# A change to a kernel

A Trainium2 kernel in raw Bass. Each change is traced through the code before it is run; then its result is given, and at the end why.

## The inputs

From the reference program:

~~~python
D_MODEL = 2048
BATCH = 1
SEQ = 256
DEPTH = 1
DIFF_HEADS = 8
DIFF_D = 64
NSA_HEADS = 8
NSA_KV = 2
NSA_GROUP = NSA_HEADS // NSA_KV
NSA_DK = 128
NSA_DV = 128
CMP_LEN = 32
CMP_STRIDE = 16
CMP_HIDDEN = 256
SLC_LEN = 64
SLC_TOPK = 16
WINDOW = 512
N_BUCKETS = 32
MAX_DISTANCE = 128
D_FF = 5632
CONV_W = 3
Q_BLOCK = 128
EPS = 1e-6
NEG = -1e30
FORCE = 1e30
TINY = 1e-30
DIFF_QK = DIFF_HEADS * 2 * DIFF_D
DIFF_V = DIFF_HEADS * 2 * DIFF_D
NSA_Q = NSA_HEADS * NSA_DK
NSA_K = NSA_KV * NSA_DK
NSA_V = NSA_KV * NSA_DV
N_GATES = NSA_HEADS * 3
SPLIT_SIZES = (DIFF_QK, DIFF_QK, DIFF_V, NSA_Q, NSA_K, NSA_V, NSA_K, NSA_V, NSA_K, NSA_V, N_GATES)
IN_COLS = 2 * DIFF_QK + DIFF_V + NSA_Q + 3 * (NSA_K + NSA_V) + N_GATES
MIX_WIDTH = DIFF_HEADS * 2 * DIFF_D + NSA_HEADS * NSA_DV
ATTN_WIDTH = D_MODEL // 2
HEAD_DIM = 64
N_Q_HEADS = ATTN_WIDTH // HEAD_DIM
N_KV_HEADS = 2
GROUP = N_Q_HEADS // N_KV_HEADS
KV_WIDTH = N_KV_HEADS * HEAD_DIM
WINDOW_2 = 128
BLOCK = 128
def setup_inputs(seed=0):
    out = dict(first_inputs(seed))
    for name, value in second_inputs(seed + 1).items():
        if name != "x":
            out[name + "_2"] = value
    return out
def setup_inputs(seed=0):
    import zlib
    import numpy as np
    out = dict(_drawn_inputs(seed))
    spreads = {}
    factors = {'lambda_q2': 8.0,
     'cmp_pos_k': 8.0,
     'conv_b': 5.884,
     'rnn_lb_logits_2': 8.0,
     'rnn_norm_gain_2': 3.908}
    for name, (base, spread) in spreads.items():
        noise = np.random.default_rng([zlib.crc32(name.encode()), seed]).standard_normal(out[name].shape)
        drawn = base * np.exp(spread * noise) if base else spread * noise
        out[name] = __import__('jax').numpy.asarray(drawn.astype(out[name].dtype))
    for name, factor in factors.items():
        out[name] = (out[name] * factor).astype(out[name].dtype)
    return out
~~~

## The kernel

This version passes the check below. Parts that the changes do not touch are left out, as marked.

~~~python
import math
import numpy as np
import concourse.bass as bass
from concourse import mybir
from contextlib import ExitStack
F32 = mybir.dt.float32
F32R = mybir.dt.float32r
I32 = mybir.dt.int32
ALU = mybir.AluOpType
ACT = mybir.ActivationFunctionType
AX = mybir.AxisListType
P = 128
D = 2048
S = 256
TT = S // P
KC = D // P
# ... lines 17 to 20 left out
HN = 8
NKV = 2
GATES = HN * 3
# ... lines 24 to 30 left out
F1 = 5632
# ... lines 32 to 39 left out
STAGES = 8
SPLITS = 4
AHEAD = 3
TILE = 1024
# ... lines 44 to 69 left out
REGION1_TILES = IN1_TILES + 32
# ... lines 71 to 82 left out
DIFF_BANK = (4, 5, 6, 7)
# ... lines 84 to 105 left out
        self.turned = turned
# ... lines 107 to 158 left out
def build(nc, w, out, scratch, roots):
    G = plan()
    ctx = ExitStack()
    sems = {}
    def ev(name):
        if name not in sems:
            sems[name] = ctx.enter_context(nc.semaphore(name))
        return sems[name]
# ... lines 167 to 193 stand in the diff
        KSW = sb("KSW", [P, 4, S], F32, mixer1)
        DV = sb("DV", [P, TT, 1024], F32, mixer1)
        VS = sb("VS", [P, TT, 256], F32, mixer1)
        VWG = sb("VWG", [P, TT, 256 + GATES], F32, mixer1)
        branch_out = sb("branch_out", [P, HN, S], F32, mixer1)
        bias = sb("bias", [P, 16, S], F32, mixer1)
        work = sb("work", [P, 7 * SK], F32, mixer1)
        pcs = sb("pcs", [P, TT, HN, 32], F32, mixer1)
# ... lines 202 to 212 stand in the diff
        probsT = work[:, 3 * SK:7 * SK].rearrange("p (a k) -> p a k", a=4)
        vecs = DV[:, 0, 0:6 * P].rearrange("p (r j) -> p r j", r=6)
# ... lines 215 to 218 left out
        blocks = grow[:, :].rearrange("p (v l g c) -> p v l g c", v=2, l=CMP_LEN, g=NKV)
# ... lines 220 to 222 left out
        pcT = KCV[:, 0:2, :]
        logitsT = KCV[:, 0:2, :].rearrange("p k (t q) -> p k t q", t=TT)
# ... lines 225 to 231 stand in the diff
        IR = sb("IR", [P, TT, 1024], F32, mixer2)
        GR = sb("GR", [P, TT, 1024], F32, mixer2)
        attT = sb("attT", [P, HR * TT, P], F32, mixer2)
        sig_g = sb("sig_g", [P, TT, NW], F32, mixer2)
        sinks = sb("sinks", [P, 2, HA], F32, mixer2)
        mixer2.close()
        QAT = win[:, 0:2048].rearrange("p (c s) -> p c s", c=8)
        KD = win[:, 2048:2560].rearrange("p (v s) -> p v s", v=NKV)
        kdup = win[:, 2560:3072].rearrange("p (t v u d) -> p t v u d", t=TT, v=NKV, u=2)
# ... lines 241 to 252 left out
        def spans_of(e, first=0, heads=HR):
            n = (HR * S) >> e
            at = slice(n // HR * first, n // HR * (first + heads))
# ... lines 256 to 263 stand in the diff
        pre = sb("pre", [P, 4, S + 2], F32, both)
        both.close()
        gT2 = sb("gT2", [P, 32, 2 * S], F32R, ffn)
        ffn.close()
        lowsum = grow[:, 0:4 * S].rearrange("p (a s) -> p a s", a=4)
        post = grow[:, 4 * S:8 * S].rearrange("p (a s) -> p a s", a=4)
        PS = ctx.enter_context(nc.psum_tensor("PS", [P, 8, 512], F32))
# ... lines 271 to 275 left out
        GAIN = {"n1": 0, "n2": 16, "n3": 32, "n4": 48, "attn": 64, "subln": 72, "rnn": 73, "one": 74}
        C_LB = 76
        def gain_of(turn, c):
            if turn == "mix1":
                at = GAIN["subln"] if c < HD else GAIN["one"]
            elif turn == "mix2":
                at = GAIN["attn"] + c if c < 8 else GAIN["rnn"]
            else:
                at = GAIN[turn] + c
            return cols[:, at:at + 1]
        def src_of(turn, t, c):
            if turn == "mix1":
                return DV[:, t, c * P:(c + 1) * P]
            if turn == "mix2":
                return wout[:, t, c * P:(c + 1) * P] if c < 8 else GR[:, t, (c - 8) * P:(c - 7) * P]
            return x[:, t, c * P:(c + 1) * P]
        WT = {"down1a": (w["w_down"][0], 0), "down1b": (w["w_down"][0], 24),
              "out2": (w["w_out_2"][0], 0),
              "down2a": (w["w_down_2"][0], 0), "down2b": (w["w_down_2"][0], 32)}
        UP = {"up1a": (w["w_up"][0], 0, F1, 256), "up1b": (w["w_up"][0], 12 * 256, F1, 256),
              "up2a": (w["w_up_2"][0], 0, 256, 512), "up2b": (w["w_up_2"][0], 8 * 512, 256, 512)}
        PAIRS = {"down1a": 2, "down1b": 0, "out2": 2, "down2a": 2, "down2b": 2}
        def width(name, b):
            return NW
        def used(n):
            return n + SPLITS
        def tok_order(eng, name, tile, take, before, defer, extra, ahead, beside=None):
# ... lines 303 to 393 left out
            def tok(name):
                g = G[name]
                if PAIRS[name]:
                    with sp.Fori(0, PAIRS[name]) as i:
                        for b in range(2):
                            tok_block(name, i, b, i * (2 * g.tiles) + (g.first + b * g.tiles))
                for b in range(2 * PAIRS[name], g.blocks):
                    tok_block(name, None, b, g.first + b * g.tiles)
# ... lines 402 to 448 left out
        def _(pool):
# ... lines 450 to 461 left out
            pool.memset(ones[:, :], 1.0).then_inc(ev("constants_set"), 1)
# ... lines 463 to 490 left out
            pool.wait_ge(ev("actlo_n1"), KC)
# ... lines 492 to 497 left out
            pool.wait_ge(ev("cols"), 1)
# ... lines 499 to 549 left out
        def _(act):
            def first_tile(name, j):
                n = G[name].first
                act.wait_ge(ev("tile_used"), used(n + j - SPLITS + 1))
                act.wait_ge(ev(f"landed{j}"), 16 * (n // STAGES + 1))
                wd = in2_width(j) if name == "in2" else TILE
                nc.scalar.activation(whi[:, j % SPLITS, 0:wd], stage[:, j, 0:wd], ACT.Copy).then_inc(ev("hi_done"), 1)
# ... lines 557 to 581 left out
            def tok(name, dst, before=None, defer=False, beside=None):
                g = G[name]
                junk = PS[:, 4 * (1 - g.turned):4 * (1 - g.turned) + 4, :]
                def tile(i, b, j, n):
                    s = b * g.tiles + j
                    wd = TC * (width(name, b) if i is None else NW)
                    act.wait_ge(ev("tile_used"), used(n - SPLITS + 1))
                    act.wait_ge(ev(f"landed{s % STAGES}"), turn_at(name, i, s))
                    nc.scalar.activation(whi[:, s % SPLITS, 0:wd], stage[:, s % STAGES, 0:wd], ACT.Copy)\
                        .then_inc(ev("hi_done"), 1)
                def take(i, b):
                    col, nb, bank, wd = place(name, i, b)
                    if dst == "squares of sums":
                        act.wait_ge(ev("acc_free"), nb + (g.acc + 3))
                    else:
                        act.wait_ge(ev("tile_used"), used((nb + 1) * g.tiles + g.first))
                    act.wait_ge(ev("begun"), 1)
                    if name in NORMED:
                        for t in range(TT):
                            src = yacc[:, t, span(col, wd)] if dst == "squares of sums" else PS[:, 2 * bank + t, 0:wd]
                            last = nc.scalar.activation(junk[:, 2 * bank + t, :], src, ACT.Square, accum_out=parts[:, t, span(nb, 1)])
                        last.then_inc(ev("part"), 1)
                        return
                    for t in range(TT):
                        last = nc.scalar.activation(dst[:, t, span(col, wd)], PS[:, 4 * g.turned + 2 * bank + t, 0:wd], ACT.Copy)
                    last.then_inc(ev("acc_free"), 1)
                tail = tok_order(act, name, tile, take, before, defer, None, None, beside)
                if tail is not None:
                    return tail
                if name not in NORMED:
                    act.wait_ge(ev("acc_free"), 2 + g.acc + g.blocks)
# ... lines 613 to 623 left out
                    if j < 2:
                        squares_of_x(n, (2 + j,))
                return one_piece
# ... lines 627 to 633 stand in the diff
                gT = gT1 if conv else gT2
                def tiles(i, js):
                    for j in js:
                        act.wait_ge(ev("tile_used"), used(i * FT + (g.first + j - SPLITS + 1)))
                        act.wait_ge(ev(f"landed{j}"), i * 16 + (g.first // STAGES + 1) * 16)
                        nc.scalar.activation(whi[:, j % SPLITS, :], stage[:, j, :], ACT.Copy).then_inc(ev("hi_done"), 1)
                        if beside is not None and isinstance(i, int) and i == 0:
                            beside(j - 4)
                def low_sums(i, s):
                    act.wait_ge(ev("tile_used"), used(i * FT + (g.first + FT)))
                    nc.scalar.activation(lowsum, PS[:, 4 * (s ^ g.turned):4 * (s ^ g.turned) + 4, S:2 * S], ACT.Copy).then_inc(ev("low_out"), 1)
                def first_tap(i):
# ... lines 646 to 648 left out
                    for a in range(4):
                        f = i * 2 + (2 * (g.acc if name == "up1b" else 0) + a % 2 + F1 // P * (a // 2))
                        nc.scalar.activation(post[:, a, :], pre[:, a, 2:2 + S], ACT.Identity,
                                             scale=convT[:, 2, span(f, 1)], bias=convT[:, 3, span(f, 1)])\
# ... lines 653 to 657 left out
                def high_parts(i):
# ... lines 659 to 661 left out
                    nc.scalar.activation(gT[:, span(i * k, k), 0:S], post[:, 0:k, :], ACT.Copy).then_inc(ev("g_hi"), 1)
# ... lines 663 to 697 left out
            for j in range(AHEAD):
                act.wait_ge(ev(f"landed{j}"), 16)
                nc.scalar.activation(whi[:, j, :], stage[:, j, :], ACT.Copy).then_inc(ev("hi_done"), 1)
# ... lines 701 to 703 left out
            def in1_low_sums(k):
                b = 2 * (k % 2)
                act.wait_ge(ev("tile_used"), used(IN1_FIRST[k] + 4))
                nc.scalar.activation(in1_dst(k), PS[:, b:b + 2, S:2 * S], ACT.Copy, scale=in1_root(k)).then_inc(ev("in1_low"), 1)
# ... lines 708 to 720 left out
            def branch_turned(r):
# ... lines 722 to 724 left out
                nc.scalar.activation(probsT[:, r % 2, :], PS[:, 5, 0:SK], ACT.Copy).then_inc(ev("branch_pt_out"), 1)
            def branches_out(h):
                act.wait_ge(ev("branch_pv_mm"), 2 * h + 2)
                nc.scalar.activation(branch_out[:, h, :], PS[:, 6, 0:S], ACT.Copy).then_inc(ev("branch_o"), 1)
            def diff_exp(r):
                act.wait_ge(ev("diff_max"), r + 1)
                for m in range(2):
                    for q, (lo, hi) in enumerate(((0, P), (P, SK))):
                        last = nc.scalar.activation(scores[:, m, lo:hi], scores[:, m, lo:hi], ACT.Exp,
                                                    bias=stat[:, r % 2, 2 * m + q:2 * m + q + 1],
                                                    accum_out=stat[:, r % 2, 4 + 2 * m + q:5 + 2 * m + q])
                last.then_inc(ev("diff_exp"), 1)
            def diff_turned(r):
                act.wait_ge(ev("diff_pt_mm"), r + 1)
                if r < 4:
                    act.wait_ge(ev("branch_pv_mm"), 2 * HN)
                else:
                    act.wait_ge(ev("diff_pv_mm"), r - 3)
                nc.scalar.activation(probsT[:, r % 4, :], PS[:, 6, 0:SK], ACT.Copy).then_inc(ev("diff_pt_out"), 1)
# ... lines 744 to 751 left out
            def compressed_part(v):
                act.wait_ge(ev("cmp_used"), 8 * (v + 1))
                act.wait_ge(ev("blocks_done"), 9)
                nc.scalar.activation(part[:, v, :], PS[:, 7, 0:HID], ACT.Copy).then_inc(ev("part_out"), 1)
# ... lines 756 to 763 left out
            def compressed_turned(k):
                act.wait_ge(ev("pc_mm"), k + 1)
                nc.scalar.activation(pcT[:, k, :], PS[:, 7, S:2 * S], ACT.Copy).then_inc(ev("pc_out"), 1)
            def branch_high(i):
# ... lines 768 to 779 stand in the diff
                    act.wait_ge(ev("part"), b)
                act.wait_ge(ev("tile_used"), used(end + 1))
# ... lines 782 to 785 left out
            for n in range(AHEAD, REGION1_TILES):
                wd = region1_width(n)
                act.wait_ge(ev("tile_used"), used(n - SPLITS + 1))
                act.wait_ge(ev(f"landed{n % STAGES}"), 16 * (n // STAGES + 1))
                nc.scalar.activation(whi[:, n % SPLITS, 0:wd], stage[:, n % STAGES, 0:wd], ACT.Copy).then_inc(ev("hi_done"), 1)
# ... lines 791 to 827 left out
                if n == 38:
                    act.wait_ge(ev("in1_tok"), 4)
                    nc.scalar.activation(gates[:, :, :], VWG[:, :, 256:256 + GATES], ACT.Sigmoid).then_inc(ev("gates_done"), 1)
# ... lines 831 to 874 left out
            def window_turned(s):
# ... lines 876 to 878 left out
                nc.scalar.activation(probsT2[:, s % 2, :], PS[:, 5 + 2 * (s % 2), 0:SK], ACT.Copy).then_inc(ev("pt_out2"), 1)
# ... lines 880 to 903 left out
            def cross_out():
                act.wait_ge(ev("level_mm"), 8)
                nc.scalar.activation(crossT, PS[:, 5:7, :].rearrange("p a (h t) -> p (a h) t", t=P), ACT.Copy).then_inc(ev("cross_out"), 1)
# ... lines 907 to 913 left out
            for n in range(FIRST["in2"], IN2_TILES + AHEAD):
                wd = in2_width(n)
                act.wait_ge(ev("tile_used"), used(G["in2"].first + n - SPLITS + 1))
                act.wait_ge(ev(f"landed{n % STAGES}"), 16 * ((G["in2"].first + n) // STAGES + 1))
                nc.scalar.activation(whi[:, n % SPLITS, 0:wd], stage[:, n % STAGES, 0:wd], ACT.Copy).then_inc(ev("hi_done"), 1)
# ... lines 919 to 961 left out
        def _(dve):
# ... lines 963 to 967 left out
            def tok(name, add, before=None, extra=None, beside=None):
                g = G[name]
                def tile(i, b, j, n):
                    s = b * g.tiles + j
                    wd = TC * (width(name, b) if i is None else NW)
                    dve.wait_ge(ev("hi_done"), n + 1)
                    nc.vector.tensor_tensor(wlo[:, s % SPLITS, 0:wd], stage[:, s % STAGES, 0:wd],
                                            whi[:, s % SPLITS, 0:wd].bitcast(F32), ALU.subtract).then_inc(ev("lo_done"), 1)
                def take(i, b):
                    col, nb, bank, wd = place(name, i, b)
                    if add:
                        dve.wait_ge(ev("tile_used"), used((nb + 1) * g.tiles + g.first))
                        for t in range(TT):
                            last = nc.vector.tensor_tensor(yacc[:, t, span(col, wd)], PS[:, 4 * g.turned + 2 * bank + t, 0:wd],
                                                           yacc[:, t, span(col, wd)], ALU.add)
                        last.then_inc(ev("acc_free"), 1)
                    dve.wait_ge(ev("grow_in"), 16 * (NORMED[name] + 1))
                    dve.wait_ge(ev("part"), nb + (5 * NORMED[name] + 1))
                    for t in range(TT):
                        src = yacc[:, t, span(col, wd)] if add else PS[:, 2 * bank + t, 0:wd]
                        last = nc.vector.tensor_tensor(yacc[:, t, span(col, wd)], src, grow[:, span(col, wd)], ALU.mult)
                    if not add:
                        last.then_inc(ev("acc_free"), 1)
                tok_order(dve, name, tile, take if name in NORMED else None, before, False, extra, None, beside)
            def feat(name, conv, before=None, beside=None):
                g = G[name]
                gT = gT1 if conv else gT2
                def tiles(i, js):
                    for j in js:
                        dve.wait_ge(ev("hi_done"), i * FT + (g.first + j + 1))
                        nc.vector.tensor_tensor(wlo[:, j % SPLITS, :], stage[:, j, :], whi[:, j % SPLITS, :].bitcast(F32),
                                                ALU.subtract).then_inc(ev("lo_done"), 1)
                        if beside is not None and isinstance(i, int) and i == 0:
                            beside(j - 4)
                def join(i, s):
                    dve.wait_ge(ev("low_out"), i + (g.acc + 1))
                    to = pre[:, :, 2:2 + S] if conv else lowsum
                    nc.vector.tensor_tensor(to, PS[:, 4 * (s ^ g.turned):4 * (s ^ g.turned) + 4, 0:S], lowsum, ALU.add).then_inc(ev("pre_done"), 1)
# ... lines 1006 to 1030 left out
                def low_parts(i):
                    k = 2 if conv else 4
                    dve.wait_ge(ev("g_hi"), i + (g.acc + 1))
                    nc.vector.tensor_tensor(gT[:, span(i * k, k), S:2 * S], post[:, 0:k, :],
                                            gT[:, span(i * k, k), 0:S].bitcast(F32), ALU.subtract).then_inc(ev("g_lo"), 1)
# ... lines 1036 to 1074 left out
                    if j == 1:
                        root_of_x(k, n)
                return beside_tiles
# ... lines 1078 to 1085 stand in the diff
                me(nc.vector.tensor_reduce(small[:, 22:24], parts[:, :, 0:3], AX.X, ALU.add))
                me(nc.vector.tensor_scalar(small[:, 22:24], small[:, 22:24], 1.0 / D, EPS, ALU.mult, ALU.add))
            def last_part(name, add, t, nxt=None):
# ... lines 1089 to 1113 left out
            def passage(name, add, nxt, turn):
# ... lines 1115 to 1140 left out
            dve.sem_inc(ev("lo_done"), STAGES)
# ... lines 1142 to 1150 left out
            nc.vector.memset(cols[:, 74:75], 1.0).then_inc(ev("gains"), 1)
            split_turned("n1", range(8))
            for j in range(AHEAD):
                dve.wait_ge(ev("hi_done"), j + 1)
                nc.vector.tensor_tensor(wlo[:, j, :], stage[:, j, :], whi[:, j, :].bitcast(F32), ALU.subtract).then_inc(ev("lo_done"), 1)
                if j < 2:
                    split_turned("n1", range(8 + 4 * j, 12 + 4 * j))
            def other_vectors():
# ... lines 1159 to 1161 left out
                nc.vector.tensor_copy(posT[:, :, :], PS[:, 7, 128:192].rearrange("p (v l) -> p v l", v=2)).then_inc(ev("cols"), 1)
            def lambdas():
                dve.wait_ge(ev("lam_in"), 64)
                dve.wait_ge(ev("cols"), 1)
# ... lines 1166 to 1224 left out
            def diff_front(r):
                dve.wait_ge(ev("diff_log_mm"), r + 1)
                if r == 0:
                    dve.wait_ge(ev("branch_pt_mm"), 2 * HN)
                else:
                    dve.wait_ge(ev("diff_probs"), r)
                nm = stat[:, r % 2, 0:4].rearrange("p (m q) -> p m q", q=2)
# ... lines 1232 to 1236 left out
            def diff_weigh(r):
                dve.wait_ge(ev("diff_exp"), r + 1)
                st = stat[:, r % 2, :]
# ... lines 1240 to 1260 left out
                    o = DV[:, t, 4 * k * P:(4 * k + 4) * P].rearrange("p (h d) -> p h d", h=4)
                    nc.vector.tensor_tensor(o, o, root[:, :, t, :].broadcast_to((P, 4, P)), ALU.mult).then_inc(ev("mixed1"), 1)
# ... lines 1263 to 1270 stand in the diff
            def masked(src, k, op):
                for t in range(TT):
                    mask = keepc[:, k, t, :].rearrange("p (o c) -> p o c", o=1).broadcast_to((P, HN, NC))
                    last = nc.vector.tensor_tensor(pcs[:, t, :, 0:NC], src[:, t, :, 0:NC], mask, op)
                me(last)
            def compressed_taken():
                dve.wait_ge(ev("kc_mm"), 1)
                nc.vector.tensor_copy(kcT[:, :], PS[:, 7, 0:32])
                nc.vector.tensor_copy(vc4[:, :, :].rearrange("p g d -> p (g d)"), PS[:, 7, S:2 * S]).then_inc(ev("kc_out"), 1)
# ... lines 1280 to 1282 left out
            def compressed_scores():
# ... lines 1284 to 1286 left out
                raw = PS[:, 7, :].rearrange("p (t h c) -> p t h c", h=HN, t=TT)
                for t in range(TT):
                    mask = keepc[:, 0, t, :].rearrange("p (o c) -> p o c", o=1).broadcast_to((P, 4, NC))
                    for g in range(NKV):
# ... lines 1291 to 1296 left out
                nc.vector.tensor_tensor(flat_p, flat_p, wide(0), ALU.subtract).then_inc(ev("cmp_shift"), 1)
# ... lines 1298 to 1305 left out
            def compressed_added(h):
                dve.wait_ge(ev("cmp_o_mm"), h + 1)
                dve.wait_ge(ev("branch_o"), h + 1)
                nc.vector.tensor_tensor(branch_out[:, h, :], PS[:, 7, S:2 * S], branch_out[:, h, :], ALU.add).then_inc(ev("branch_sum"), 1)
# ... lines 1310 to 1316 stand in the diff
                dve.wait_ge(ev("part"), b + 1)
                for t in range(TT):
# ... lines 1319 to 1321 left out
            for n in range(AHEAD, REGION1_TILES):
                wd = region1_width(n)
                dve.wait_ge(ev("hi_done"), n + 1)
                nc.vector.tensor_tensor(wlo[:, n % SPLITS, 0:wd], stage[:, n % STAGES, 0:wd],
                                        whi[:, n % SPLITS, 0:wd].bitcast(F32), ALU.subtract).then_inc(ev("lo_done"), 1)
# ... lines 1327 to 1497 left out
            for n in range(FIRST["in2"], IN2_TILES + AHEAD):
                wd = in2_width(n)
                dve.wait_ge(ev("hi_done"), G["in2"].first + n + 1)
                nc.vector.tensor_tensor(wlo[:, n % SPLITS, 0:wd], stage[:, n % STAGES, 0:wd],
                                        whi[:, n % SPLITS, 0:wd].bitcast(F32), ALU.subtract).then_inc(ev("lo_done"), 1)
# ... lines 1503 to 1565 left out
        def _(pe):
            def chunk(o, lhs, k, s, c, t, ends):
                h, l = whi[:, s, c * NW:(c + 1) * NW], wlo[:, s, c * NW:(c + 1) * NW]
                ah, al = lhs[:, k, t * P:(t + 1) * P], lhs[:, k, S + t * P:S + (t + 1) * P]
# ... lines 1570 to 1572 left out
            def held_tiles(name, lhs, base):
                T = G[name].tiles
                for t in range(TT):
                    for j in range(T - HELD, T):
                        if t == 0:
                            pe.wait_ge(ev("lo_done"), base + (j + 1 + STAGES))
                        for c in range(TC):
                            last = chunk(PS[:, LAST_BANK[name] + t, :], lhs, TC * j + c, (base + j) % SPLITS, c, t, j == T - 1)
                        if t == 1:
                            last.then_inc(ev("tile_used"), 1)
                    if t == 0:
                        last.then_inc(ev("half_tile"), 1)
            def turn_chunks(turn, cs, t=0):
                for c in cs:
# ... lines 1587 to 1589 left out
                    if t == 1 and c % 2:
                        last.then_inc(ev("turned_" + turn), 1)
# ... lines 1592 to 1605 left out
            def last_chunks(turn):
                n = {"n2": 0, "n3": 1, "n4": 2}[turn]
                pe.wait_ge(ev("actlo_" + turn), 4)
# ... lines 1609 to 1611 left out
            def tok(name, lhs, up=None, turned=None, extra=None, between=None):
                g, pairs = G[name], PAIRS[name]
                T = g.tiles
                def one(i, b, base):
                    _, nb, bank, wd = place(name, i, b)
                    pe.wait_ge(ev("acc_free"), nb + (g.acc + 1))
                    ends = name in NORMED and i is None and b == g.blocks - 1
                    for j in range(T - HELD if ends else T):
                        if between is not None and b == 0:
                            between(j)
                        if turned is not None and b == 0:
                            pe.wait_ge(ev("actlo_" + turned), max(4, TC * (j + 1)))
                        if up is not None and b == 0 and j == T - (2 if up.startswith("up2") else 1):
                            pe.wait_ge(ev("g_lo"), 1 + G[up].acc + G[up].blocks)
                        s = (b * T + j) % SPLITS
                        pe.wait_ge(ev("lo_done"), base + (j + 1 + STAGES))
                        for c in range(TC):
                            for t in range(TT):
                                last = chunk(PS[:, 4 * g.turned + 2 * bank + t, 0:wd], lhs, TC * j + c, s, c, t, j == T - 1)
                        last.then_inc(ev("tile_used"), 1)
                    if ends:
                        held_tiles(name, lhs, base)
                if up is not None:
                    pe.wait_ge(ev("pre_done"), 1 + G[up].acc + G[up].blocks)
                    pe.wait_ge(ev("g_lo"), G[up].acc + G[up].blocks)
                if between is not None:
                    pairs = 0
                elif name in NORMED and pairs:
                    pairs -= 1
                if pairs:
                    with pe.Fori(0, pairs) as i:
                        for b in range(2):
                            one(i, b, i * (2 * T) + (g.first + b * T))
                for b in range(2 * pairs, g.blocks):
                    if extra is not None:
                        extra(b)
                    one(None, b, g.first + b * T)
            def feat(name, down=None, turned=None):
                g = G[name]
                def one(i, s):
                    new = turned is not None and isinstance(i, int) and i == 0
# ... lines 1653 to 1655 left out
                    for j in range(FT):
                        if new and j == 1:
                            last_chunks(turned)
                        pe.wait_ge(ev("lo_done"), i * FT + (g.first + j + 1 + STAGES))
                        for c in range(FC):
                            k = j % (FT // 2) * FC + c
                            if new and j < FT // 2:
                                pe.wait_ge(ev("actlo_" + turned), k + 1)
# ... lines 1664 to 1674 stand in the diff
                    one(0, 0)
                    one(1, 1)
                with pe.Fori(1 if turned is not None else 0, g.blocks // 2) as r:
                    for s in range(2):
                        one(r * 2 + s, s)
            def turn(name, ready, n):
                for c in range(KC):
                    if name == "n1" and c == 10:
                        pe.wait_ge(ev("urow"), 2)
                    if name == "n1" and c == 14:
# ... lines 1685 to 1690 left out
            pe.sem_inc(ev("tile_used"), SPLITS)
# ... lines 1692 to 1697 left out
            turn("n1", "x_in", 32)
            def other_vectors():
                pe.wait_ge(ev("actlo_n1"), KC)
# ... lines 1701 to 1706 left out
            def root_row_made():
                pe.wait_ge(ev("diag"), TT)
                pe.wait_ge(ev("constants_set"), 2)
                for t in range(TT):
                    last = nc.tensor.matmul(PS[:, 4, t * P:(t + 1) * P], ones[:, :], rootd[:, t, :], start=True, stop=True)
                last.then_inc(ev("row_mm"), 1)
            def in1_tile(n):
                k, j = in1_block(n)
                kind, _, wd = IN1_BLOCKS[k]
                bank, s = 2 * (k % 2), n % SPLITS
# ... lines 1717 to 1723 left out
                pe.wait_ge(ev("lo_done"), n + 1 + STAGES)
                if kind == "feat":
                    for c in range(FC):
# ... lines 1727 to 1736 stand in the diff
            def tok_tile(bank, s, wd, first):
                for c in range(TC):
                    at_k = first + c
# ... lines 1740 to 1746 stand in the diff
                return last
            def out1_here(n):
                b, q = out1_tile(n)
                if q == 0:
# ... lines 1751 to 1754 left out
                    if b == 3:
                        pe.wait_ge(ev("actlo_mix1"), KC)
                    if b == 2:
                        pe.wait_ge(ev("diff_o"), HD)
                        pe.wait_ge(ev("actlo_mix1"), HN + 4)
                if b < 2:
                    pe.wait_ge(ev("actlo_mix1"), TC * (q + 1))
                pe.wait_ge(ev("lo_done"), n + 1 + STAGES)
                tok_tile(2 * (b % 2) + 4 * (b // 2), n % SPLITS, NW, TC * q).then_inc(ev("tile_used"), 1)
# ... lines 1764 to 1848 left out
            def diff_scores(r):
                pe.wait_ge(ev("in1_rooted"), 5 + r // 2)
                if r == 0:
                    pe.wait_ge(ev("branch_max"), 2 * HN)
                    pe.wait_ge(ev("branch_pt_out"), 2 * HN)
# ... lines 1854 to 1861 left out
            def diff_turn(r):
                pe.wait_ge(ev("diff_probs"), r + 1)
                if r == 0:
                    pe.wait_ge(ev("branch_o"), HN)
# ... lines 1866 to 1870 left out
            def diff_values(r):
                pe.wait_ge(ev("diff_pt_out"), r + 1)
                pe.wait_ge(ev("in1_tok"), 6 if r < 4 else 8)
                if r == 0:
                    pe.wait_ge(ev("branch_sum"), HN)
                elif r <= 4:
                    pe.wait_ge(ev("diff_o"), r)
                elif r == 6:
                    pe.wait_ge(ev("actlo_mix1"), HN + 2)
# ... lines 1880 to 1885 left out
            def diff_chunks(k):
# ... lines 1887 to 1892 left out
                for c in range(4 * k, 4 * k + 4):
                    for t in range(TT):
                        at = c % 2 * S + t * P
                        last = nc.tensor.transpose(PS[:, DIFF_BANK[c // 2], at:at + P], src_of("mix1", t, c), ident[:, :])
                    if c % 2:
                        last.then_inc(ev("turned_mix1"), 1)
            for n in range(REGION1_TILES - HELD):
# ... lines 1900 to 1930 left out
                    diff_chunks(n // 105)
                if n < IN1_TILES:
# ... lines 1933 to 1939 stand in the diff
            feat("up1b", "down1a")
            tok("down1b", gT1, "up1b")
            passage("down1b", "n3")
            def in2_tile(n):
                k, j = in2_block(n)
                kind, _, wd = IN2_BLOCKS[k]
                banks, s = IN2_BANKS[k], n % SPLITS
# ... lines 1947 to 1955 left out
                if k == 0 and j == 2:
                    last_chunks("n3")
                if k == 0:
                    pe.wait_ge(ev("actlo_n3"), TC * (j + 1))
                pe.wait_ge(ev("lo_done"), G["in2"].first + n + 1 + STAGES)
                if kind == "feat":
                    for c in range(FC):
# ... lines 1963 to 1972 stand in the diff
                            pe.wait_ge(ev("in2_tok"), 2 * TOK_NO[k - 1] + 1)
                        for c in range(TC):
# ... lines 1975 to 1981 stand in the diff
                        if t == 0 and j == 7 and k >= 13:
                            last.then_inc(ev("first_half"), 1)
                last.then_inc(ev("tile_used"), 1)
            def key_turn():
                pe.wait_ge(ev("kdup"), 1)
                pe.wait_ge(ev("actlo_n3"), KC)
                for v in range(NKV):
# ... lines 1989 to 1992 left out
            def window_pair(p):
# ... lines 1994 to 1998 left out
                for first, last, keys in ((0, P, P), (P, S, S)):
                    for u in range(2):
                        rows = slice(64 * u, 64 * u + 64)
                        done = nc.tensor.matmul(PS[:, 4 + 2 * u, first:first + keys], QAT[rows, p, first:last],
                                                KD[rows, 2 * p // (HA // NKV), 0:keys], start=True, stop=True)
# ... lines 2004 to 2013 left out
            def window_values(p):
                pe.wait_ge(ev("pt_out2"), 2 * p + 2)
                v = P + 2 * p // (HA // NKV) * 64
# ... lines 2017 to 2081 left out
            def turn_mix2(p):
# ... lines 2083 to 2088 left out
                for c in (2 * p, 2 * p + 1):
                    for t in range(TT):
                        last = nc.tensor.transpose(PS[:, MIX2_BANK[p], c % 2 * S + t * P:c % 2 * S + (t + 1) * P],
                                                   src_of("mix2", t, c), ident[:, :])
# ... lines 2093 to 2109 left out
                        turn_mix2(p)
                in2_tile(n)
            def last_turned(j):
# ... lines 2113 to 2119 stand in the diff
            feat("up2b", "down2a")
            tok("down2b", gT2, "up2b")
_INS = ["x", "pre_mix_norm", "w_in", "lambda_q1", "lambda_k1", "lambda_q2", "lambda_k2", "diff_subln", "cmp_pos_k",
# ... lines 2123 to 2144 left out
~~~

## The check

Each version is built for the chip and then run in the instruction-level simulator with its race detector on. The run must end, and the outputs must be finite and agree with the reference within bounds. A version can fail by a data race, a semaphore race, a deadlock, NaN or inf, wrong values, a read of memory that it has not written, or a refusal by the build. The simulator fills memory that was never written with NaN and refuses most reads of bytes that still belong to an earlier tile.

## Change 1, to the kernel above

~~~diff
--- before.py
+++ after.py
@@ -167,27 +167,28 @@
     with ctx:
         def sb(name, shape, dt=F32, on=ctx):
             return on.enter_context(nc.sbuf_tensor(name, shape, dt))
+        cols = sb("cols", [P, 96])
+        convT = sb("convT", [P, 4, 2 * F1 // P])
+        stat = sb("stat", [P, 2, 16])
+        stage = sb("stage", [P, STAGES, TILE])
         whi = sb("whi", [P, SPLITS, TILE], F32R)
         wlo = sb("wlo", [P, SPLITS, TILE], F32R)
-        stage = sb("stage", [P, STAGES, TILE])
         x = sb("x", [P, TT, D])
         ident = sb("ident", [P, P])
         grow = sb("grow", [P, D])
-        cols = sb("cols", [P, 96])
         posT = sb("posT", [P, 2, CMP_LEN])
-        convT = sb("convT", [P, 4, 2 * F1 // P])
         small = sb("small", [P, 24])
         hstat = sb("hstat", [P, 3, 16])
         lbs = sb("lbs", [P, 48])
         half = sb("half", [P, 1])
         parts = sb("parts", [P, TT, 8])
-        stat = sb("stat", [P, 2, 16])
         root_row = sb("root_row", [P, S])
-        here = ExitStack()
-        actT = sb("actT", [P, KC, 2 * S], F32R, here)
-        here.close()
         mixer1 = ExitStack()
-        sb("actT_place1", [P, KC, 2 * S], F32R, mixer1)
+        vc4 = sb("vc4", [P, NKV, P], F32, mixer1)
+        ones = sb("ones", [P, P], F32, mixer1)
+        gates = sb("gates", [P, TT, GATES], F32, mixer1)
+        sb("behind1", [P, 64 // 4], F32, mixer1)
+        act1 = sb("act1", [P, KC, 2 * S], F32R, mixer1)
         DQK = sb("DQK", [P, 2, HD, S], F32, mixer1)
         NQ = sb("NQ", [P, HN, S], F32, mixer1)
         KCV = sb("KCV", [P, 4, S], F32, mixer1)
@@ -202,11 +203,8 @@
         keepc = sb("keepc", [P, 2, TT, NC], F32, mixer1)
         cst = sb("cst", [P, 3, TT, HN], F32, mixer1)
         kcT = sb("kcT", [P, 32], F32, mixer1)
-        vc4 = sb("vc4", [P, NKV, P], F32, mixer1)
         hid = sb("hid", [P, 2, 2, 32], F32, mixer1)
         stack = sb("stack", [P, 32], F32, mixer1)
-        ones = sb("ones", [P, P], F32, mixer1)
-        gates = sb("gates", [P, TT, GATES], F32, mixer1)
         mixer1.close()
         scores = work[:, 0:2 * SK].rearrange("p (m k) -> p m k", m=2)
         probs = work[:, 2 * SK:3 * SK]
@@ -225,7 +223,7 @@
         squares = KSW[:, 0, :]
         rootd = KSW[:, 3, :].rearrange("p (t q) -> p t q", t=TT)
         mixer2 = ExitStack()
-        sb("actT_place2", [P, KC, 2 * S], F32R, mixer2)
+        act2 = sb("act2", [P, KC, 2 * S], F32R, mixer2)
         win = sb("win", [P, 9216], F32, mixer2)
         wout = sb("wout", [P, TT, 1024], F32, mixer2)
         FRT = sb("FRT", [P, HR, S], F32, mixer2)
@@ -256,8 +254,17 @@
             if e == 0:
                 return FRT[:, :, :].rearrange("p h s -> p (h s)")[:, at]
             return spans[:, 2048 - 2 * n:2048 - n][:, at]
+        up1 = ExitStack()
+        sb("behind_up1", [P, 320 // 4], F32, up1)
+        actu1 = sb("actu1", [P, KC, 2 * S], F32R, up1)
+        up1.close()
+        up2 = ExitStack()
+        sb("behind_up2", [P, 448 // 4], F32, up2)
+        actu2 = sb("actu2", [P, KC, 2 * S], F32R, up2)
+        up2.close()
+        acts = {"n1": act1, "mix1": act1, "n2": actu1, "n3": act2, "mix2": act2, "n4": actu2}
         ffn = ExitStack()
-        sb("actT_place", [P, KC, 2 * S], F32R, ffn)
+        sb("act_place", [P, KC * 2 * S + 1728 // 4], F32R, ffn)
         yacc = sb("yacc", [P, TT, D], F32, ffn)
         both = ExitStack()
         gT1 = sb("gT1", [P, 24, 2 * S], F32R, both)
@@ -627,7 +634,7 @@
             def split_turned(turn, chunks=range(KC), banks=range(8)):
                 for c in chunks:
                     act.wait_ge(ev("turned_" + turn), c // 2 + 1)
-                    nc.scalar.activation(actT[:, c, 0:S], PS[:, banks[c // 2], (c % 2) * S:(c % 2 + 1) * S], ACT.Copy,
+                    nc.scalar.activation(acts[turn][:, c, 0:S], PS[:, banks[c // 2], (c % 2) * S:(c % 2 + 1) * S], ACT.Copy,
                                          scale=gain_of(turn, c)).then_inc(ev("acthi_" + turn), 1)
             def feat(name, conv, before=None, beside=None):
                 g = G[name]
@@ -768,12 +775,12 @@
                 act.wait_ge(ev("tile_used"), used(IN1_FIRST[-1] + i + 1))
                 for h in (2 * i, 2 * i + 1):
                     act.wait_ge(ev("branch_sum"), h + 1)
-                    nc.scalar.activation(actT[:, h, 0:S], branch_out[:, h, :], ACT.Copy).then_inc(ev("acthi_mix1"), 1)
+                    nc.scalar.activation(act1[:, h, 0:S], branch_out[:, h, :], ACT.Copy).then_inc(ev("acthi_mix1"), 1)
             def diff_high(p):
                 act.wait_ge(ev("tile_used"), used(IN1_FIRST[-1] + 4 + p + 1))
                 act.wait_ge(ev("turned_mix1"), p + 1)
                 for c in (2 * p, 2 * p + 1):
-                    nc.scalar.activation(actT[:, HN + c, 0:S], PS[:, DIFF_BANK[p], c % 2 * S:(c % 2 + 1) * S], ACT.Copy,
+                    nc.scalar.activation(act1[:, HN + c, 0:S], PS[:, DIFF_BANK[p], c % 2 * S:(c % 2 + 1) * S], ACT.Copy,
                                          scale=gain_of("mix1", c)).then_inc(ev("acthi_mix1"), 1)
             def out1_squares(b, end):
                 if b:
@@ -1078,8 +1085,8 @@
             def split_turned(turn, chunks=range(KC), banks=range(8)):
                 for c in chunks:
                     dve.wait_ge(ev("acthi_" + turn), c // 2 * 2 + 2)
-                    nc.vector.scalar_tensor_tensor(actT[:, c, S:2 * S], PS[:, banks[c // 2], (c % 2) * S:(c % 2 + 1) * S],
-                                                   gain_of(turn, c), actT[:, c, 0:S].bitcast(F32),
+                    nc.vector.scalar_tensor_tensor(acts[turn][:, c, S:2 * S], PS[:, banks[c // 2], (c % 2) * S:(c % 2 + 1) * S],
+                                                   gain_of(turn, c), acts[turn][:, c, 0:S].bitcast(F32),
                                                    ALU.mult, ALU.subtract).then_inc(ev("actlo_" + turn), 1)
             def first_parts(name):
                 dve.wait_ge(ev("part"), 5 * NORMED[name] + 3)
@@ -1263,8 +1270,8 @@
             def diff_low(p):
                 dve.wait_ge(ev("acthi_mix1"), HN + 2 * p + 2)
                 for c in (2 * p, 2 * p + 1):
-                    nc.vector.scalar_tensor_tensor(actT[:, HN + c, S:2 * S], PS[:, DIFF_BANK[p], c % 2 * S:(c % 2 + 1) * S],
-                                                   gain_of("mix1", c), actT[:, HN + c, 0:S].bitcast(F32),
+                    nc.vector.scalar_tensor_tensor(act1[:, HN + c, S:2 * S], PS[:, DIFF_BANK[p], c % 2 * S:(c % 2 + 1) * S],
+                                                   gain_of("mix1", c), act1[:, HN + c, 0:S].bitcast(F32),
                                                    ALU.mult, ALU.subtract).then_inc(ev("actlo_mix1"), 1)
             def wide(k):
                 return flat_c[:, k, :].rearrange("p (n o) -> p n o", o=1).broadcast_to((P, HN * TT, NC))
@@ -1310,7 +1317,7 @@
             def branch_low(i):
                 dve.wait_ge(ev("acthi_mix1"), 2 * i + 2)
                 for h in (2 * i, 2 * i + 1):
-                    nc.vector.tensor_tensor(actT[:, h, S:2 * S], branch_out[:, h, :], actT[:, h, 0:S].bitcast(F32), ALU.subtract)\
+                    nc.vector.tensor_tensor(act1[:, h, S:2 * S], branch_out[:, h, :], act1[:, h, 0:S].bitcast(F32), ALU.subtract)\
                         .then_inc(ev("actlo_mix1"), 1)
             def out1_weighed(b):
                 dve.wait_ge(ev("grow_in"), 16)
@@ -1664,11 +1671,11 @@
                             for f in range(2):
                                 o = PS[:, 4 * (s ^ g.turned) + 2 * (j // (FT // 2)) + f, :]
                                 at = slice(c * FW + f * P, c * FW + (f + 1) * P)
-                                nc.tensor.matmul(o, whi[:, j % SPLITS, at], actT[:, k, :], start=k == 0, stop=False)
+                                nc.tensor.matmul(o, whi[:, j % SPLITS, at], (actu1 if name.startswith("up1") else actu2)[:, k, :], start=k == 0, stop=False)
                             for f in range(2):
                                 o = PS[:, 4 * (s ^ g.turned) + 2 * (j // (FT // 2)) + f, :]
                                 at = slice(c * FW + f * P, c * FW + (f + 1) * P)
-                                last = nc.tensor.matmul(o[:, S:2 * S], wlo[:, j % SPLITS, at], actT[:, k, 0:S],
+                                last = nc.tensor.matmul(o[:, S:2 * S], wlo[:, j % SPLITS, at], (actu1 if name.startswith("up1") else actu2)[:, k, 0:S],
                                                         start=False, stop=k == KC - 1)
                         last.then_inc(ev("tile_used"), 1)
                 if turned is not None:
@@ -1727,10 +1734,10 @@
                         at_k = FC * j + c
                         for f in range(2):
                             o, at = PS[:, bank + f, :], slice(c * FW + f * P, c * FW + (f + 1) * P)
-                            nc.tensor.matmul(o, whi[:, s, at], actT[:, at_k, :], start=at_k == 0, stop=False)
+                            nc.tensor.matmul(o, whi[:, s, at], act1[:, at_k, :], start=at_k == 0, stop=False)
                         for f in range(2):
                             o, at = PS[:, bank + f, :], slice(c * FW + f * P, c * FW + (f + 1) * P)
-                            last = nc.tensor.matmul(o[:, S:2 * S], wlo[:, s, at], actT[:, at_k, 0:S], start=False, stop=at_k == KC - 1)
+                            last = nc.tensor.matmul(o[:, S:2 * S], wlo[:, s, at], act1[:, at_k, 0:S], start=False, stop=at_k == KC - 1)
                 else:
                     last = tok_tile(bank, s, wd, TC * j)
                 last.then_inc(ev("tile_used"), 1)
@@ -1740,7 +1747,7 @@
                     h, l = whi[:, s, c * wd:(c + 1) * wd], wlo[:, s, c * wd:(c + 1) * wd]
                     for t in range(TT):
                         o = PS[:, bank + t, 0:wd]
-                        ah, al = actT[:, at_k, t * P:(t + 1) * P], actT[:, at_k, S + t * P:S + (t + 1) * P]
+                        ah, al = act1[:, at_k, t * P:(t + 1) * P], act1[:, at_k, S + t * P:S + (t + 1) * P]
                         nc.tensor.matmul(o, ah, h, start=at_k == 0, stop=False)
                         nc.tensor.matmul(o, ah, l, start=False, stop=False)
                         last = nc.tensor.matmul(o, al, h, start=False, stop=at_k == KC - 1)
@@ -1933,7 +1940,7 @@
                     in1_tile(n)
                 else:
                     out1_here(n)
-            held_tiles("out1", actT, REGION1_TILES - 8)
+            held_tiles("out1", act1, REGION1_TILES - 8)
             passage("out1", "n2")
             feat("up1a", turned="n2")
             tok("down1a", gT1, "up1a")
@@ -1963,10 +1970,10 @@
                         at_k = FC * j + c
                         for f in range(2):
                             o, at = PS[:, banks[f], :], slice(c * FW + f * P, c * FW + (f + 1) * P)
-                            nc.tensor.matmul(o, whi[:, s, at], actT[:, at_k, :], start=at_k == 0, stop=False)
+                            nc.tensor.matmul(o, whi[:, s, at], act2[:, at_k, :], start=at_k == 0, stop=False)
                         for f in range(2):
                             o, at = PS[:, banks[f], :], slice(c * FW + f * P, c * FW + (f + 1) * P)
-                            last = nc.tensor.matmul(o[:, S:2 * S], wlo[:, s, at], actT[:, at_k, 0:S], start=False, stop=at_k == KC - 1)
+                            last = nc.tensor.matmul(o[:, S:2 * S], wlo[:, s, at], act2[:, at_k, 0:S], start=False, stop=at_k == KC - 1)
                 else:
                     for t in range(TT):
                         if t == 1 and j == 0 and k >= 14:
@@ -1975,7 +1982,7 @@
                             at_k = TC * j + c
                             h, l = whi[:, s, c * wd:(c + 1) * wd], wlo[:, s, c * wd:(c + 1) * wd]
                             o = PS[:, banks[t], 0:wd]
-                            ah, al = actT[:, at_k, t * P:(t + 1) * P], actT[:, at_k, S + t * P:S + (t + 1) * P]
+                            ah, al = act2[:, at_k, t * P:(t + 1) * P], act2[:, at_k, S + t * P:S + (t + 1) * P]
                             nc.tensor.matmul(o, ah, h, start=at_k == 0, stop=False)
                             nc.tensor.matmul(o, ah, l, start=False, stop=False)
                             last = nc.tensor.matmul(o, al, h, start=False, stop=at_k == KC - 1)
@@ -2113,7 +2120,7 @@
                 if j == 3:
                     for p in (6, 7):
                         turn_mix2(p)
-            tok("out2", actT, turned="mix2", between=last_turned)
+            tok("out2", act2, turned="mix2", between=last_turned)
             passage("out2", "n4")
             feat("up2a", turned="n4")
             tok("down2a", gT2, "up2a")
~~~

### Trace

1. Hunks in order.
- Allocation 1: `cols`, `convT`, `stat`, `stage` move to the front. `actT` and `actT_place1` go. `mixer1` now begins `vc4`, `ones`, `gates`, `behind1` (64 bytes), `act1`.
- Allocation 2: `vc4`, `ones`, `gates` leave the tail of `mixer1`.
- Allocation 3: `actT_place2` becomes `act2`, first in `mixer2`.
- Allocation 4: `up1` holds 320 bytes then `actu1`, `up2` holds 448 bytes then `actu2`. The dict `acts` is new. In `ffn`, `act_place` is `KC * 2 * S + 1728 // 4` elements, followed by `yacc`.
- ScalarE: `split_turned` writes `acts[turn]`; `branch_high` and `diff_high` write `act1`.
- VectorE: `split_turned`, `diff_low`, `branch_low` likewise.
- TensorE: `feat` reads `actu1` or `actu2`; in1 and out1 read `act1`; `held_tiles("out1", act1, ...)`; in2 and out2 read `act2`.
- No semaphore, bank or wait changes.

2. Names. `acts` maps n1 and mix1 to `act1`, n2 to `actu1`, n3 and mix2 to `act2`, n4 to `actu2`. Readers: in1 and out1 use `act1`; `feat("up1a")` and `feat("up1b")` use `actu1` through `name.startswith("up1")`; in2 and out2 use `act2`; up2a and up2b use `actu2`. Each reader matches its writer, and dtype F32R and shape `[P, KC, 2 * S]` are those of `actT`. Closed. Any use of `actT` in left-out lines cannot be checked.

3. Persistent bytes per partition: 384 + 1408 + 128 = 1920; `stage` 32768, giving 34688; `whi`, `wlo`, `x` 3 × 16384, giving 83840; `ident` 512, `grow` 8192, `posT` 256, giving 92800; `small` 96, `hstat` 192, `lbs` 192, `half` 4, `parts` 64, `root_row` 1024. The sum is 94372, or about 94400 with `half` rounded up. The move changes order, not total. Call this base B.

4. Does it all still fit? `ffn` with `gT2`: 34496 + 16384 + 65536 = 116416, so B + 116416 = 210816. The Trainium skill gives about 208 KiB usable, 212992 bytes. It fits with about 2,000 to spare. `mixer1` grows by just the 64 bytes of `behind1`. Its total depends on `SK` and `NC`, set in lines left out. Taking `SK` = 384 and `NC` = 15 as guesses: `act1` 32768, `DQK` 16384, `NQ` 8192, `KCV` and `KSW` 8192, `DV` 8192, `VS` 2048, `VWG` 2240, `branch_out` 8192, `bias` 16384, `work` 10752, `pcs` 2048, `keepc` 240, `cst` 192, `kcT` 128, `hid` 512, `stack` 128, and the front 1792. That is 118384, and B added gives 212784, just under. No refusal follows from these numbers, though the margin is thin.

5. Offsets from B of the overlapping arenas.
- `mixer1`: `vc4` 0..1024, `ones` ..1536, `gates` (2 × 24 × 4 = 192) ..1728, `behind1` ..1792, `act1` 1792..34560, `DQK` 34560 on.
- `mixer2`: `act2` 0..32768, `win` 32768..69632.
- `actu1` 320..33088, `actu2` 448..33216.
- `ffn`: `act_place` 0..34496, `yacc` (2 × 2048 × 4 = 16384) 34496..50880.
`act_place` reserves 1728 bytes ahead of an activation buffer, but `act1` starts at 1792. So `yacc` begins 64 bytes before `act1` ends.

6. Which elements are these? The last 64 bytes of `act1` are `act1[:, 15, 496:512]`: the low half of chunk 15, token block t=1, last 16 tokens. On the `yacc` side they are `yacc[:, 0, 0:16]`. Would coarser rounding remove it? With 128-byte rounding `gates` takes 256 and `behind1` 128, so `act1` ends at 34688 while `yacc` starts at 34560. Finer rounding leaves the 64 bytes. The overlap stays.

7. Is `act1` still read when `yacc` is written? Writers of the bytes: `diff_low(3)` writes `act1[:, 15, S:2 * S]` on VectorE, the sixteenth `actlo_mix1`. Readers: `tok_tile` with `at_k = first + c`, `TC * q` = 14, c = 1, t = 1: `al = act1[:, 15, S + P:S + 2 * P]`, i.e. columns 384..511. Every one of out1's four blocks reads it at q = 7; block 3 reads it in `held_tiles`, or before it if `HELD` were 0.

8. `yacc` for out1 is filled in `out1_weighed(b)`. Its printed waits are `dve.wait_ge(ev("grow_in"), 16)` and `dve.wait_ge(ev("part"), b + 1)`, then a loop over t; the store (lines 1319 to 1321) is left out. The same job in the VectorE `tok` is `nc.vector.tensor_tensor(yacc[:, t, span(col, wd)], src, grow[:, span(col, wd)], ALU.mult)`, so block 0, t = 0 targets `yacc[:, 0, 0:512]`, which contains the 16 shared elements.

9. What releases block 0? `part` reaches 1 after ScalarE's `out1_squares(0, end)`, which waits `act.wait_ge(ev("tile_used"), used(end + 1))`. That requires tiles up to `end`, the last of block 0 by its name and use, and nothing after it. Trip b=0: VectorE may write once `part` = 1. Trip b=3: TensorE waits just `actlo_mix1` >= KC and `lo_done` before reading `al` for chunk 15. Neither wait holds back the store of block 0; whether `lo_done` covers it depends on the left-out call sites. With banks 0, 2, 4, 6 for the four blocks, no bank is reused either, so no acc-free wait separates them.

10. Could all `out1_weighed` calls come after TensorE has finished? The call sites are left out. `first_parts` waits for `part` of `5 * NORMED[name] + 3` and reduces `parts[:, :, 0:3]`, so three blocks are treated as finished ahead of the fourth. The weighing is parameterised by block with a wait on only that block's `part`. Even if the call came late in VectorE's program, its printed waits for b = 0 do not cover `held_tiles` of block 3. A later left-out wait ahead of the call could, but none is printed. The Trainium skill's overview says engines run independently and unsynchronised access to the same memory is a hazard.

11. The old layout for comparison: `actT` 0..32768 and `yacc` from 32768 on, abutting; no shared byte. The new hazard is therefore created here by 1728 against 1792.

12. Other overlaps. `actu1` against `act1`: n2 writes need `turned_n2`, incremented by TensorE transposes issued after `held_tiles`; the TensorE page says matmuls complete in program order, so `act1` reads are over. `actu1` and `actu2` end below 34496, clear of `yacc`. `act2` ends at 32768, also clear. `ones`, `vc4`, `gates` lie under `actu1`, written only after the mixer.

13. `yacc` in out2 now covers `win[:, 432:4528]` instead of `win[:, 0:4096]`. What lives in `win` past 4096 is left out; the first write of out2 comes after block 0, which has consumed all `mix2` chunks. No fault shown there.

14. Weighing. The sole fault found is VectorE's `yacc[:, 0, 0:16]` store of out1 block 0 against TensorE's reads of `act1[:, 15, 496:512]` in later blocks, unordered in the printed waits. Values would also be corrupted if the store lands first, but the race detector should meet the unordered pair earlier. The left-out call sites leave some room for a pass; a data race is the forecast.

Verdict before the run: it fails with a data race (chance of passing: 17 in 100).

### Result

The version failed with a data race.

~~~text
RaceCondition: Single-core race (core 0)
WRITE(yacc) without proper synchronization with prior op WRITE(act1) which is DVE instruction #23, but this WRITE is only synchronized with DVE instructions through #14.
Prior Instruction I-5235 : DVE TensorScalarPtr wait:S[acthi_n1]>=16 out=[dt.float32r@act1_set+7936:[[8192, 128], [1, 256]]] in=[dt.float32@PS_set+3840:[[4096, 128], [1, 256]], dt.float32@cols_set+15:[[96, 128], [1, 1]], dt.float32@act1_set+7680:[[8192, 128], [1, 256]]] op0=AluOpType.mult reverse0=False op1=AluOpType.subtract reverse1=False apply_transpose=False is_tensor_scalar_addr=False is_scalar_tensor_tensor=True is_tensor_tensor_scan=False negate_second_output=False  update:S[actlo_n1]++1
Current Instruction I-1949 : ACT Activation out=[dt.float32@yacc_set:[[4096, 128], [1, 1024]], dt.float32@parts_set+4:[[16, 128], [1, 1]]] in=[dt.float32@x_set:[[4096, 128], [1, 1024]], 0, 1, 0] func=ActivationFunctionType.Square 
~~~

## Trying a fix

Steps 5, 6 and 11 found this 64-byte overlap. I-5235 writes `act1` from 7936 = 15 × 512 + 256; ScalarE's Square scratch, I-1949, writes `yacc` from 0, synchronized only through DVE #14, not #23. Reserving 1792 bytes in `act_place` separates every pair and keeps the placement of `act1`.

~~~diff
--- before.py
+++ after.py
@@ -265,5 +265,5 @@
         acts = {"n1": act1, "mix1": act1, "n2": actu1, "n3": act2, "mix2": act2, "n4": actu2}
         ffn = ExitStack()
-        sb("act_place", [P, KC * 2 * S + 1728 // 4], F32R, ffn)
+        sb("act_place", [P, KC * 2 * S + 1792 // 4], F32R, ffn)
         yacc = sb("yacc", [P, TT, D], F32, ffn)
         both = ExitStack()
~~~

`act1` ends at 1792 + 32768 = 34560, where `yacc` and `DQK` now both begin, so the old relation between those two returns. The `ffn` total rises by 64 bytes to B + 116480, still inside about 208 KiB. Remaining risks are early-placed `ones`, `vc4` and `gates` being used after an activation buffer covers them, and `yacc` over `win[:, 448:4544]` in out2. Both rest on left-out lines; a pass is likely. Chance of passing: 84 in 100.

The patched version passed the check.

The run confirms that 64 more bytes in `act_place` suffice; the patched version was not run on a chip. The patch cures the fault without new waits and keeps every placement of the activation buffers. It gives up 64 bytes of space in `ffn`, and `yacc` moves up by as much. The risks the forecast left to left-out lines, later use of `ones`, `vc4` and `gates` and `yacc` over `win`, raised no failure in the check.

## Why change 1 failed

The rule that decides is the message's: two writes to one place need an order. The Trainium skill's overview page also calls unsynchronized concurrent access to the same memory a real hazard. Before the change no wait was needed between these two, since `actT` ended exactly where `yacc` began. A chip would be harmed if the Square lands second: in1 reads `act1[:, at_k, :]` with squares in its last 16 low parts.

The trace in hindsight. The forecast was right. Steps 5 and 6 decided it: the 64 shared bytes, 34496 against 34560, recount exactly. The accessors were another pair. Step 7 lists "Writers of the bytes: `diff_low(3)`"; the n1 `split_turned` also writes them, and in1 reads them. Step 14 names the out1 store and TensorE reads as "The sole fault found"; the reported pair is ScalarE's Square against VectorE's n1 write, earlier in the kernel. The out1 pair is likely too, but was not reported; the patched version has no such overlap. Steps 8 to 10 rested on left-out store lines and call sites, and step 4 on guessed `SK` and `NC`. Step 9's "TensorE waits just" is unsupported too, since lines 1751 to 1754 of `out1_here` are left out. The failure arose in a run, so the build's space doubt in step 4 is settled.

To carry over. When a change gives overlaid arenas different padding, compare each buffer's end with every overlaid buffer's start in bytes, then list all writers and readers of the shared bytes, scratch outputs of accumulating activations included, and ask what orders each pair in which one writes.
